# A change to a kernel

A Trainium2 kernel in raw Bass. Each change is traced through the code before it is run; then its result is given, and at the end why.

## The inputs

From the reference program:

~~~python
D_MODEL = 1024
BATCH = 1
SEQ = 256
DEPTH = 1
CHUNK = 64
Q_BLOCK = 2 * CHUNK
SB_HEADS = 8
SB_HEAD_DIM = 64
SB_WIDTH = SB_HEADS * SB_HEAD_DIM
SSM_GROUP = 16
SSM_WIDTH = 512
SSM_GROUPS = SSM_WIDTH // SSM_GROUP
SSM_STATE = 64
PLE_DIM = 256
N_EXPERTS = 32
TOP_K = 4
D_FF = D_MODEL
SWIGLU_LIMIT = 7.0
SWIGLU_ALPHA = 1.702
MOE_BLOCK = 256
EPS = 1e-6
IN_COLS = 3 * SB_WIDTH + SSM_WIDTH + 2 * D_MODEL
kernel_name = "hybrid_stickbreak_s5_moe_ple"
_drawn_inputs = setup_inputs
def setup_inputs(seed: int = 0) -> dict:
    key = jax.random.key(seed)
    ks = iter(jax.random.split(key, 40))
    f32 = jnp.float32
    L = DEPTH
    def nrm(shape, scale):
        return jax.random.normal(next(ks), shape, f32) * scale
    def gain(shape):
        return 1.0 + 0.05 * jax.random.normal(next(ks), shape, f32)
    n_idx = jnp.arange(SSM_STATE, dtype=f32)
    return {
        "x": nrm((BATCH, SEQ, D_MODEL), 1.0),
        "p": nrm((DEPTH, BATCH, SEQ, PLE_DIM), 1.0),
        "g_mix": gain((L, D_MODEL)),
        "w_in": nrm((L, D_MODEL, IN_COLS), D_MODEL ** -0.5),
        "g_q": gain((L, SB_HEAD_DIM)),
        "g_k": gain((L, SB_HEAD_DIM)),
        "w_attn_branch": nrm((L, SB_WIDTH, D_MODEL), SB_WIDTH ** -0.5),
        "a_re": -0.5 + nrm((L, SSM_GROUPS, SSM_STATE), 0.01),
        "a_im": math.pi * n_idx + nrm((L, SSM_GROUPS, SSM_STATE), 0.01),
        "log_dt": jax.random.uniform(next(ks), (L, SSM_GROUPS), f32,
                                     math.log(1e-3), math.log(1e-1)),
        "b_re": nrm((L, SSM_GROUPS, SSM_STATE, SSM_GROUP), (2 * SSM_GROUP) ** -0.5),
        "b_im": nrm((L, SSM_GROUPS, SSM_STATE, SSM_GROUP), (2 * SSM_GROUP) ** -0.5),
        "c_re": nrm((L, SSM_GROUPS, SSM_GROUP, SSM_STATE), (2 * SSM_STATE) ** -0.5),
        "c_im": nrm((L, SSM_GROUPS, SSM_GROUP, SSM_STATE), (2 * SSM_STATE) ** -0.5),
        "d_skip": gain((L, SSM_WIDTH)),
        "w_glu": nrm((L, SSM_WIDTH, 2 * D_MODEL), SSM_WIDTH ** -0.5),
        "b_glu": nrm((L, 2 * D_MODEL), 0.01),
        "w_out": nrm((L, D_MODEL, D_MODEL), D_MODEL ** -0.5),
        "g_ffn": gain((L, D_MODEL)),
        "w_router": nrm((L, D_MODEL, N_EXPERTS), D_MODEL ** -0.5),
        "b_router": nrm((L, N_EXPERTS), 0.01),
        "w_up": nrm((L, N_EXPERTS, D_MODEL, 2 * D_FF), D_MODEL ** -0.5),
        "b_up": nrm((L, N_EXPERTS, 2 * D_FF), 0.01),
        "w_down": nrm((L, N_EXPERTS, D_FF, D_MODEL), D_FF ** -0.5),
        "b_down": nrm((L, N_EXPERTS, D_MODEL), 0.01),
        "g_ple_gate": gain((L, D_MODEL)),
        "w_ple_gate": nrm((L, D_MODEL, D_MODEL), D_MODEL ** -0.5),
        "w_ple_proj": nrm((L, PLE_DIM, D_MODEL), PLE_DIM ** -0.5),
        "g_ple_post": gain((L, D_MODEL)),
    }
def setup_inputs(seed=0):
    import zlib
    import numpy as np
    out = dict(_drawn_inputs(seed))
    spreads = {}
    factors = {'g_q': 2.717,
     'g_k': 3.195,
     'a_re': 8.0,
     'b_re': 3.043,
     'b_im': 3.704,
     'b_glu': 5.382,
     'b_up': 8.0,
     'b_down': 8.0,
     'g_ple_gate': 6.874}
    for name, (base, spread) in spreads.items():
        noise = np.random.default_rng([zlib.crc32(name.encode()), seed]).standard_normal(out[name].shape)
        drawn = base * np.exp(spread * noise) if base else spread * noise
        out[name] = __import__('jax').numpy.asarray(drawn.astype(out[name].dtype))
    for name, factor in factors.items():
        out[name] = (out[name] * factor).astype(out[name].dtype)
    return out
~~~

## The kernel

This version passes the check below. Parts that the changes do not touch are left out, as marked.

~~~python
from contextlib import ExitStack
import concourse.bass as bass
from concourse import mybir
P = 128
HALF = P // 2
BANK = 512
NBANKS = 8
F32 = mybir.dt.float32
BF16 = mybir.dt.bfloat16
I32 = mybir.dt.int32
ALU = mybir.AluOpType
ACT = mybir.ActivationFunctionType
AX = mybir.AxisListType.X
EPS = 1e-6
# ... lines 15 to 26 left out
CAP = 64
EARLY_GATES = 1
# ... lines 29 to 40 left out
def order_of_banks():
    def x(blk):
        return [f"x{4 * blk + j}" for j in range(4)]
    jobs = ["ht0", "ht1", "gm", "rs0", "ht2", "ht3", "rs1", "par", "q0", "q1", "par2", "k0", "k1", "v0", "qt0", "qt1", "kt0", "kt1", "v1"]
    jobs += ["bt0", "bt1", "ct0", "ct1", "u0", "z0", "z1", "u1", "z2", "z3", "z4", "z5", "o0", "g0", "z6", "z7", "o1"]
# ... lines 46 to 52 stand in the diff
                 w_glu, b_glu, w_out, g_ffn, w_router, b_router, w_up, b_up, w_down, b_down,
                 g_ple_gate, w_ple_gate, w_ple_proj, g_ple_post, out):
    _, SEQ, D = x.shape
    PLE = p.shape[3]
# ... lines 57 to 59 left out
    E = w_router.shape[2]
    F = w_down.shape[2]
    DH = g_q.shape[1]
    H = w_attn.shape[1] // DH
    TB = SEQ // P
    DT = D // P
    WT = W // P
# ... lines 67 to 69 left out
    BANKS = order_of_banks()
    with ExitStack() as ctx:
        def sem(name):
            return ctx.enter_context(nc.semaphore(name))
        def sb(name, cols, dt=F32):
            return ctx.enter_context(nc.sbuf_tensor(name, [P, cols], dt))
        PLACES, PLACE = 9, 4096
        ring = sb("ring", PLACES * PLACE)
        arena = sb("arena", 14848)
        ident = sb("ident", P)
# ... lines 80 to 87 left out
        bank = [ctx.enter_context(nc.psum_tensor(f"bank{i}", [P, BANK], F32)) for i in range(NBANKS)]
        def area(at, *dims):
            n = 1
            for d in dims:
                n *= d
            ap = ring[:, at:at + n] if at < PLACES * PLACE else arena[:, at - PLACES * PLACE:at - PLACES * PLACE + n]
            if len(dims) == 2:
                return ap.rearrange("p (a b) -> p a b", a=dims[0])
            if len(dims) == 3:
                return ap.rearrange("p (a b c) -> p a b c", a=dims[0], b=dims[1])
            return ap
        def spread(ap, n):
            return ap.unsqueeze(2).broadcast_to([ap.shape[0], ap.shape[1], n])
        A_TC, A_Q, A_K, A_QT, A_KT, A_X, A_HT, A_V, A_UT, A_OT, A_GY, A_GATE, A_BT, A_CT = (
# ... lines 102 to 114 left out
        GATE = area(A_GATE, 2 * DT, SEQ)
# ... lines 116 to 118 left out
        SOFT = area(A_Q, 4, 384)
# ... lines 120 to 128 left out
        B_BAR = area(A_GATE + 1024, 2, TILES, 2 * GC)
        C_RAW = area(A_GATE + 2048, 2, WT, N)
        C_MASK = area(A_GATE + 2560, 2, WT, P)
        S5 = area(A_GATE + 3584, 32, TILES)
        PR = area(A_OT, P)
        LDT = area(A_OT + 128, 2)
        SZ = area(A_X, 4, SEQ)
# ... lines 136 to 142 stand in the diff
        ACTT = area(A_V + 3072, WT, P)
        Y = area(A_V + 2048, 512)
        WSEL = area(A_V + 3584, TB, P)
        WSELT = area(A_V + 3840, TB, P)
        BUP = area(A_V, 512)
        BUP_IN = area(A_V + 2048, 2 * 512)
        ACTS = area(A_V + 2048, 3, 512)
        SELF = area(A_BT + 2048, CAP)
        PLEV = area(A_X, TB, D)
        GPOST = area(A_BT, D)
        PIN = area(A_BT + 1024, TB, PLE)
        PT_IN = area(A_BT + 1024, PLE // P, SEQ)
        BDOWN = area(A_BT + 1536, 512)
# ... lines 156 to 164 left out
        WR = area(R0 + 612, DT, E)
# ... lines 166 to 173 left out
        P_DSKIP, P_BGLU, P_GQ, P_GK = 0, 4, 20, 21
# ... lines 175 to 178 left out
        SSQ = small[:, 112:120]
# ... lines 180 to 193 left out
        TABLE = small[:, 284:285]
# ... lines 195 to 198 left out
        ONES = small[:, 448:576]
        full = [sem(f"full{i}") for i in range(NBANKS)]
        free = [sem(f"free{i}") for i in range(NBANKS)]
        arrived = [sem(f"arrived{i}") for i in range(PLACES)]
# ... lines 203 to 209 stand in the diff
                 "pg_sig fin_set stored dve_step act_step pool_step").split()
        S = {n: sem(n) for n in names}
        moe_names = ("sel_set wsel_set pick_set wt_full wt_set gx_full xs_set up_g up_u g_set sig_set act_set at_full "
                     "at_set y_full y_set sc_full sc_add dve_step").split()
        M = {n: sem("e_" + n) for n in moe_names}
        W_ORDER = [("in", i) for i in range(8)] + [("attn", 0)] + [("glu", 0), ("glu", 1)] + [("out", 0), ("out", 1)]
        EARLY = (7, 2, 3, 4, 5, 6)
# ... lines 217 to 226 stand in the diff
            return ring[:, i * PLACE:(i + n) * PLACE]
# ... lines 228 to 235 stand in the diff
                for c in range(PER_EXPERT if n < E else 2):
                    if not (n < E and c % 2 and together(n, c - 1)):
                        count[spot(n, c)] += 1
                        last[n, c] = count[spot(n, c)]
            return last, count
        LOAD, LOADS = loads()
        PER_PERIOD = [sum(spot(n, c) == i for n, c in LOAD if FIRST <= n < FIRST + PERIOD) for i in range(PLACES)]
# ... lines 243 to 246 left out
        def weight(key, a):
            return place(TURN[key][0]).rearrange("p (a n) -> p a n", a=a)
        def expert_source(e, c, n=1):
            one = slice(e, e + 1) if isinstance(e, int) else bass.ds(e, 1)
            if c < 4:
                rows, k = w_up[0, one, 4 * P * (c // 2):4 * P * (c // 2 + 1), :], 2
            else:
                rows, k = w_down[0, one, :, :], 4
# ... lines 255 to 258 left out
        def wait_full(eng, job):
            eng.wait_ge(full[BANKS[job][0]], BANKS[job][1] + 1)
        def release(ins, job):
            return ins.then_inc(free[BANKS[job][0]], 1)
        def released(eng, job):
            eng.wait_ge(free[BANKS[job][0]], BANKS[job][1] + 1)
        def ps(job):
            return bank[BANKS[job][0]]
# ... lines 267 to 295 left out
        GX, UG, UU, WTB, ATB, YB = 0, 1, 2, 3, 4, 5
# ... lines 297 to 300 left out
        PARTS = [(0, slice(0, 512), GX), (0, slice(512, D), 6), (1, slice(0, 512), 7), (1, slice(512, 768), UG),
# ... lines 302 to 306 left out
        def later_rows():
            rows = [(PR2[P_DSKIP:P_DSKIP + WT, :], d_skip[0].rearrange("(k p) -> k p", p=P)),
# ... lines 309 to 313 left out
        def _(sp):
            for t in range(TB):
                sp.dma_start(X[:, t, :], x[0, t * P:(t + 1) * P, :]).then_inc(S[f"x_in_{t}"], 16)
# ... lines 317 to 325 left out
            def load(at, src):
                sp.dma_start(place(at).rearrange("p (a n) -> p a n", a=src.shape[1]), src).then_inc(arrived[at], 16)
            def load_rows(at, src, n=1):
                sp.dma_start(place(at, n), src).then_inc(arrived[at], 16)
            held = {}
            for key in W_ORDER:
                at = TURN[key][0]
                if at in held:
                    wait_full(sp, held[at])
                src = source(key)
                if key == ("in", 0):
                    half = place(at).rearrange("p (a n) -> p a n", a=DT)
                    sp.dma_start(half[:, 0:DT // 2, :], src[:, 0:DT // 2, :]).then_inc(S["half_in"], 16)
                    sp.dma_start(half[:, DT // 2:, :], src[:, DT // 2:, :]).then_inc(arrived[at], 16)
                    for to, row in later_rows():
                        sp.dma_start(to, row).then_inc(S["later_in"], 16)
# ... lines 342 to 344 left out
                if key == ("in", 1):
                    sp.wait_ge(S["b_zero"], 1)
                    for r, src in enumerate((b_re, b_im)):
                        for q in range(2):
                            sp.dma_start(B_RAW[q * N:(q + 1) * N, r, :, q * GC:(q + 1) * GC],
                                         src[0].rearrange("(t q) n c -> q n t c", q=2)[q]).then_inc(S["bc_in"], 16)
                    for r, src in enumerate((c_re, c_im)):
# ... lines 352 to 363 stand in the diff
                    sp.wait_ge(READ[c + 3], n - 1)
                else:
                    sp.wait_ge(READ[c - 3], n)
            def load_piece(n, like, c):
                left(n, c)
                if isinstance(n, int) and (n, c) in HALVES:
                    for h, sem in enumerate((S[HALVES[n, c]], arrived[spot(n, c)])):
                        cols = slice(h * PLACE // 2, (h + 1) * PLACE // 2)
                        sp.dma_start(place(spot(n, c))[:, cols], expert_source(n, c)[:, cols]).then_inc(sem, 16)
# ... lines 373 to 392 left out
            for c, at in enumerate(GATE_AT):
                left(E, c)
                sp.dma_start(place(at), w_ple_gate[0, 4 * P * c:4 * P * (c + 1), :].rearrange("(p k) n -> p (k n)", p=P)).then_inc(
                    arrived[at], 16)
            sp.wait_ge(S["flag_set"], 1)
            crowd = sp.value_load(flag[0:1, 0:1], min_val=0, max_val=SEQ)
            with sp.If(crowd > CAP):
                sp.wait_ge(M["y_full"], E)
                with sp.Fori(0, E) as e:
                    with sp.Fori(0, PASSES) as j:
                        n = E + e * PASSES + j
                        for c in range(PER_EXPERT):
                            sp.wait_ge(READ[c], n)
                            load_rows(OVER[c], expert_source(e, c))
            for i, (t, cols, _) in enumerate(PARTS):
                sp.wait_ge(S["fin_set"], i + 1)
                sp.dma_start(out[0, t * P:(t + 1) * P, cols], X2[:, t, cols]).then_inc(S["stored"], 16)
            sp.wait_ge(S["stored"], 16 * len(PARTS))
        @block.gpsimd
        def _(pool):
# ... lines 413 to 429 left out
            pool.memset(area(A_GATE, 2 * TILES * 2 * GC), 0.0).then_inc(S["b_zero"], 1)
# ... lines 431 to 434 left out
            for i in range(TILES):
# ... lines 436 to 439 left out
                for s, table in enumerate((COS, SIN)):
                    pool.tensor_tensor(pairs(BACK[:, j, s, :]), pairs(ROT[:, i % 3, :]),
                                       table[:, i:i + 1, :].broadcast_to([P, 2, SEQ]), ALU.mult).then_inc(S["back_set"], 1)
            wait_full(pool, "g7")
            for t in range(TB):
                pool.dma_start(X2[:, t, :], x[0, t * P:(t + 1) * P, :]).then_inc(S["x_again"], 16)
            released(pool, "y3")
# ... lines 447 to 460 stand in the diff
            act.dma_start(GM[0:DT, :], g_mix[0].rearrange("(k p) -> k p", p=P)).then_inc(S["gain_mix_in"], 16)
            act.dma_start(LDT[32:48, :], log_dt[0].rearrange("(t q) -> t q", q=2)).then_inc(S["dt_in"], 16)
            for at, src in poles():
                act.dma_start(at, src).then_inc(S["params_in"], 16)
            act.wait_ge(S["ident_set"], 1)
            act.activation(RSTD[:, 0:TB], ident[:, 0:TB], ACT.Sqrt)
            for t in range(TB):
                act.wait_ge(S[f"x_in_{t}"], 16)
                act.activation(X_SQ[:, t, :], X[:, t, :], ACT.Square, accum_out=SSQ[:, t:t + 1]).then_inc(S["x_sq"], 1)
            for t in range(TB):
                act.wait_ge(S["x_ms"], t + 1)
                act.activation(RSTD[:, t:t + 1], SSQ[:, t:t + 1], ACT.Sqrt).then_inc(S["x_root"], 1)
            for i, job in enumerate(("q0", "q1", "k0", "k1")):
                wait_full(act, job)
                act.activation(SQ[:, i, :], ps(job)[:, :], ACT.Square).then_inc(S["head_sq"], 1)
# ... lines 476 to 481 left out
            act.activation(HSQ, HSQ, ACT.Sqrt).then_inc(S["head_root"], 1)
# ... lines 483 to 528 left out
            early = GATE[:, 0:2 * EARLY_GATES, :]
            act.activation(early, early, ACT.Sigmoid).then_inc(S["early_gates_set"], 1)
# ... lines 531 to 535 left out
            for i in range(DT):
                wait_full(act, f"glu{i}")
                if i >= 4:
                    act.wait_ge(S["mixed_set"], i - 3)
                act.activation(SZ[:, i % 4, :], ps(f"glu{i}")[:, SEQ:2 * SEQ], ACT.Sigmoid,
                               bias=PAR2[:, P_BGLU + DT + i:P_BGLU + DT + i + 1]).then_inc(S["sz_set"], 1)
            act.wait_ge(S["mixed_set"], DT)
            act.dma_start(GFFN.rearrange("p (c k) -> p c k", k=4),
                          g_ffn[0].rearrange("(c p k) -> p c k", p=P, k=4)).then_inc(S["gain_in"], 16)
            act.dma_start(GROUT.rearrange("p (c k) -> p c k", k=2),
                          g_ffn[0].rearrange("(c p k) -> p c k", p=P, k=2)).then_inc(S["router_in"], 16)
            act.dma_start(WR.rearrange("p (c k) n -> p c k n", k=2),
                          w_router[0].rearrange("(c p k) n -> p c k n", p=P, k=2)).then_inc(S["router_in"], 16)
# ... lines 549 to 556 stand in the diff
                act.activation(BUP[rows, :].rearrange("p (m j) -> p m j", j=4),
# ... lines 558 to 565 stand in the diff
                act.wait_ge(S["x2_ms"], t + 1)
                act.activation(RSTD[:, 2 + t:3 + t], SSQ[:, 2 + t:3 + t], ACT.Sqrt).then_inc(S["x2_root"], 1)
                act.wait_ge(S["x2_normal"], t + 1)
                cs = slice(0, 2 - t)
                act.activation(XN[:, t, :].rearrange("p (c k m) -> p c k m", c=2, k=4)[:, cs],
                               X2[:, t, :].rearrange("p (c m k) -> p c k m", c=2, k=4)[:, cs],
                               ACT.Copy, scale=RSTD[:, 2 + t:3 + t]).then_inc(S["xn_set"], 1)
            def cast(t, i):
                if i:
                    act.wait_ge(S[f"rest_set_{t}"], i)
                else:
                    act.wait_ge(S["xn_set"], t + 1)
# ... lines 578 to 592 stand in the diff
            for t in range(TB):
                act.activation(GATES[:, t, :], LOGIT[:, t, 0:E], ACT.Exp, bias=NTOP[:, t:t + 1]).then_inc(S["exp_set"], 1)
            cast(1, 1)
            cast(1, 2)
# ... lines 597 to 622 left out
            act.activation(PRT, PSQ[:, 0:TB], ACT.Sqrt).then_inc(S["pp_root"], 1)
# ... lines 624 to 650 left out
        def _(dve):
            st = Steps(dve, S["dve_step"])
            T = lambda i: S5[:, i, :]
            def ts(*a):
                return st.link(dve.tensor_scalar(*a))
# ... lines 656 to 659 left out
            def mean_plus_eps(ap, n):
                return dve.tensor_scalar(ap, ap, 1.0 / n, EPS, ALU.mult, ALU.add)
# ... lines 662 to 820 left out
            for i in range(DT):
                job = f"glu{i}"
                z = SZ[:, i % 4, :]
                dve.wait_ge(S["sz_set"], i + 1)
                release(dve.scalar_tensor_tensor(z, ps(job)[:, 0:SEQ], PAR2[:, P_BGLU + i:P_BGLU + i + 1], z,
                                                 ALU.add, ALU.mult), job)
                released(dve, job)
# ... lines 828 to 833 stand in the diff
            tt(EYES[:, 0:E], EYES[:, 0:E], EYES2, ALU.add)
            dve.wait_ge(S["slots_set"], 1)
            st.did(dve.tensor_copy(SLOT, SLOT_I))
# ... lines 837 to 839 left out
            def rest(i):
                dve.wait_ge(M["gx_full"], 1)
                dve.wait_ge(S["cast_set"], i + 1)
                dve.tensor_tensor(XN[:, 1, :], XN[:, 1, :], XB[1][:, i, :], ALU.subtract).then_inc(S["rest_set_1"], 1)
# ... lines 844 to 854 left out
            def pick(m, e):
                dve.tensor_copy(PICK, EYES[:, at(e)].broadcast_to([P, CAP])).then_inc(m["pick_set"], 1)
            pick(M, 0)
            def add_output(job, t, cols):
                wait_full(dve, job)
                part = X2[:, t, cols]
                release(dve.tensor_tensor(part, part, ps(job)[:, 0:cols.stop - cols.start], ALU.add), job)
            def turned(job, t, k0, n):
                wait_full(dve, job)
                release(dve.tensor_copy(H2T[:, k0:k0 + n, t * P:(t + 1) * P], pairs(ps(job)[:, 0:n * P], n)), job)
            def choose(t):
                wait_full(dve, f"lg{t}")
# ... lines 867 to 872 left out
                dve.tensor_tensor(CHOSEN[:, t, :], LEFT[:, t, 0:E], LOGIT[:, t, 0:E],
                                  ALU.not_equal).then_inc(S["chosen_set"], 1)
            def ranked(t):
                wait_full(dve, f"rk{t}")
                dve.wait_ge(S["chosen_set"], t + 1)
                release(dve.scalar_tensor_tensor(RANK[:, t, 0:E], ps(f"rk{t}")[:, 0:E], 1.0, CHOSEN[:, t, :],
                                                 ALU.add, ALU.mult), f"rk{t}")
# ... lines 880 to 907 stand in the diff
            dve.wait_ge(S["x2_normal"], 2)
            dve.tensor_scalar(XN[:, 1, 512:].rearrange("p (k m) -> p k m", k=4),
                              X2[:, 1, 512:].rearrange("p (m k) -> p k m", k=4),
                              RSTD[:, 3:4], None, ALU.mult).then_inc(S["xn_half"], 1)
# ... lines 912 to 922 left out
            last.then_inc(S["top_set"], 1)
# ... lines 924 to 950 left out
            def add_up(m, n, last=False):
                for q in range(4):
                    t, c = divmod(q, 2)
                    dve.wait_ge(m["sc_full"], n * 4 + q + 1)
                    part = X2[:, t, 512 * c:512 * (c + 1)]
# ... lines 956 to 1031 left out
        def _(pe):
            I = ident[:, :]
            def take(job):
                at, use = BANKS[job]
                if use:
                    pe.wait_ge(free[at], use)
                return bank[at]
            def done(ins, job):
                return ins.then_inc(full[BANKS[job][0]], 1)
            def arrive(key):
                at, use = TURN[key]
                pe.wait_ge(arrived[at], 16 * (use + 1))
# ... lines 1044 to 1121 left out
            def s5_in(blk):
                bs = [take(f"x{4 * blk + j}") for j in range(4)]
                for r in range(2):
                    for j in range(4):
                        rows = slice(32 * j, 32 * j + 32)
# ... lines 1127 to 1140 left out
            for s in range(PAIRS + 2):
                if s < PAIRS:
                    zs = [take(f"z{2 * s + q}") for q in range(2)]
                    for k, (lo, n) in enumerate(((0, SEQ), (P, P))):
                        for q in range(2):
                            rows = slice(DH * q, DH * (q + 1))
# ... lines 1147 to 1153 left out
                if 1 <= s <= PAIRS:
                    for h in (2 * s - 2, 2 * s - 1):
                        b, sp = ps(f"z{h}"), SOFT[:, h % 4, :]
# ... lines 1157 to 1159 left out
                        pe.matmul(b[:, SEQ:SEQ + P], neg_tri[:, :], sp[:, SEQ:], start=False, stop=True,
                                  skip_group_check=True).then_inc(S["cum_full"], 1)
# ... lines 1162 to 1207 left out
            for i in range(DT):
                b = take(f"glu{i}")
                for h in range(2):
                    m = i + DT * h
                    for k in range(WT):
                        if i == 0 and h == 0:
                            pe.wait_ge(S["gelu_set"], k + 1)
# ... lines 1215 to 1239 stand in the diff
                for k in range(n):
# ... lines 1241 to 1251 stand in the diff
                for w in range(2):
                    for h in range(2):
                        rows = slice(E * (2 * w + h), E * (2 * w + h + 1))
                        pe.matmul(bank[UG + w][HALF * h:HALF * (h + 1), :], PICK[rows, :], BUP[rows, :], start=True, stop=False)
            def gather_first(t, ds):
                for d in ds:
                    to = bank[GX if d < 4 else YB][:, CAP * (d % 4):CAP * (d % 4 + 1)]
                    if t == 0:
                        for part in range(3):
                            pe.matmul(to, XB[0][:, part, P * d:P * (d + 1)], SELB[:, 0, :],
                                      start=(d % 4 == 0 and part == 0), stop=False, skip_group_check=True)
                    else:
                        last = pe.matmul(to, XN[:, 1, P * d:P * (d + 1)], SELF, start=False, stop=True, skip_group_check=True)
                return last if t else None
# ... lines 1266 to 1306 stand in the diff
            pe.wait_ge(S["chosen_set"], 2)
            done(pe.matmul(b_rk[:, 0:E], tri_b[:, :], CHOSEN[:, 1, :], start=False, stop=True), "rk1")
            vacant(YB)
            gather_first(0, range(4, DT))
            pe.wait_ge(M["sel_set"], 1)
            pe.wait_ge(S["xn_set"], 2)
            gather_first(1, range(4)).then_inc(S["gx_half"], 1)
            pe.wait_ge(S["xn_half"], 1)
# ... lines 1315 to 1320 left out
            def gather(m, n):
                pe.wait_ge(m["sel_set"], n + 1)
                for d in range(DT):
                    for i in range(3 * TB):
                        part, t = divmod(i, TB)
                        last = pe.matmul(bank[GX][:, CAP * d:CAP * (d + 1)], XB[t][:, part, P * d:P * (d + 1)], SELB[:, t, :],
                                         start=(i == 0), stop=(i == 3 * TB - 1))
                last.then_inc(m["gx_full"], 1)
            def chunk(at, c):
                return place(at).rearrange("p (a n) -> p a n", a=2 if c < 4 else 4)
            def up(m, n, piece_in, beside=None, first=False):
                if first:
                    pe.wait_ge(S["xs_half"], 1)
                else:
                    pe.wait_ge(m["xs_set"], n + 1)
                for c in range(4):
                    if first and c == 2:
                        pe.wait_ge(m["xs_set"], n + 1)
                    halves = isinstance(n, int) and (n, c) in HALVES
                    if halves:
                        pe.wait_ge(S[HALVES[n, c]], 16)
                    piece = chunk(spot(n, c) if halves else piece_in(c), c)
                    for k in (2 * c, 2 * c + 1):
                        if halves and k == 2 * c + 1:
                            piece_in(c)
                        for w in range(2):
                            for h in range(2):
                                columns = piece[:, k % 2, F * w:F * (w + 1)].rearrange("p (m h j) -> p h m j", h=2, j=4)
                                last = pe.matmul(bank[UG + w][HALF * h:HALF * (h + 1), :].rearrange("p (m j) -> p m j", j=4),
                                                 XS[:, k, :], columns[:, h, :, :], start=False, stop=(k == DT - 1))
                            if k == DT - 1:
                                last.then_inc(m[("up_g", "up_u")[w]], 1)
                    if c < 3:
                        last.then_inc(READ[c], 1)
                    if beside is not None:
                        beside(c)
            def turn_ahead(i, alone=False):
                for k in (2 * i, 2 * i + 1):
                    rows = X2[:, :, 512 * (k // 4):512 * (k // 4 + 1)].rearrange("p t (m k) -> p t k m", k=4)
# ... lines 1360 to 1364 left out
            def scatter_turned():
                for i in range(4):
                    for k in (2 * i, 2 * i + 1):
                        rows = slice(HALF * (k // 4), HALF * (k // 4 + 1))
                        last = pe.matmul(bank[XT3B[i]][:, SEQ * (k % 2):SEQ * (k % 2 + 1)],
                                         Y[rows, :].rearrange("p (m k) -> p k m", k=4)[:, k % 4, :],
                                         WSELT[rows, :, :].rearrange("p t n -> p (t n)"), start=False, stop=True,
                                         skip_group_check=True)
                    last.then_inc(S["xt3_full"], 1)
            def down(m, n, piece_in, bias_of_next=True, bias_too=False):
                if bias_too:
                    pe.wait_ge(S["pp_set"], 2 * TB)
                    pe.wait_ge(S["gt_set"], 1)
                pe.wait_ge(m["act_set"], n + 1)
                rows = ACTS[:, 1, :].rearrange("p (m j) -> p j m", j=4)
                for j in range(4):
                    last = pe.transpose(bank[ATB][:, P * j:P * (j + 1)], rows[:, j, :], I)
                last.then_inc(m["at_full"], 1)
                pe.wait_ge(m["wsel_set"], n + 1)
                for t in range(TB):
                    last = pe.transpose(bank[WTB][:, P * t:P * (t + 1)], WSEL[:, t, :], I)
                last.then_inc(m["wt_full"], 1)
                if isinstance(n, int) and n == E - 1:
                    turn_ahead(3)
                pe.wait_ge(m["at_set"], n + 1)
                for h in range(2):
                    halves = isinstance(n, int) and (n, 4 + h) in HALVES
                    if halves:
                        pe.wait_ge(S[HALVES[n, 4 + h]], 16)
                    piece = chunk(spot(n, 4 + h) if halves else piece_in(4 + h), 4 + h)
                    for j in range(4):
                        if halves and j == 2:
                            piece_in(4 + h)
                        for c in range(2):
                            last = pe.matmul(bank[YB][HALF * c:HALF * (c + 1), :], ACTT[:, j, HALF * h:HALF * (h + 1)],
                                             piece[:, j, 512 * c:512 * (c + 1)],
                                             start=(h == 0 and j == 0), stop=(h == 1 and j == 3))
                    last.then_inc(READ[4 + h], 1)
                if bias_of_next:
                    up_bias(m, n + 1)
                pe.wait_ge(m["wt_set"], n + 1)
                pe.wait_ge(m["y_set"], n + 1)
                if isinstance(n, int) and n == E - 1:
                    scatter_turned()
                for q in range(4):
                    t, c = divmod(q, 2)
                    rows = slice(HALF * c, HALF * (c + 1))
                    if bias_too:
                        own = slice(E * q, E * (q + 1))
                        pe.matmul(bank[SCATTER[q]][:, :], GT[own, t, :], BDOWN[own, :], start=True, stop=False)
                    at = (SCATTER_LAST if isinstance(n, int) and n == E - 1 else SCATTER)[q]
                    pe.matmul(bank[at][:, :], WSELT[rows, t, :], Y[rows, :], start=not bias_too,
                              stop=True).then_inc(m["sc_full"], 1)
            def ring_piece(like, g=0):
                def arrive_at(c):
                    at = spot(like, c)
                    if (like, c) in LOAD:
                        pe.wait_ge(arrived[at], g * (16 * PER_PERIOD[at]) + 16 * LOAD[like, c])
                    return at
                return arrive_at
            def over_piece(passed):
                def arrive_at(c):
                    at = OVER[c]
                    pe.wait_ge(arrived[at], passed * 16 + 16 * (LOADS[at] + 1))
                    return at
                return arrive_at
            def embeddings(c):
                if c == 0:
                    pe.wait_ge(M["sc_add"], 4 * ASIDE)
                    pe.wait_ge(S["ple_in"], 32)
# ... lines 1435 to 1449 left out
                else:
                    pe.wait_ge(S["down_bias_in"], 16 * 4)
# ... lines 1452 to 1461 left out
            def period(g, aside=False):
                for j in range(FIRST, FIRST + PERIOD):
                    n = g * PERIOD + j
                    here = ring_piece(j, g)
                    now = aside and j == FIRST
                    up(M, n, here, beside=embeddings if now else None)
                    gather(M, n + 1)
                    down(M, n, here, bias_too=now)
            with pe.Fori(0, (ASIDE - FIRST) // PERIOD) as g:
                period(g)
# ... lines 1472 to 1480 stand in the diff
            for i in range(3):
                turn_ahead(i)
            down(M, E - 1, ring_piece(E - 1), bias_of_next=False)
# ... lines 1484 to 1499 left out
            def gate(part, ks):
                t, cols, at = PARTS[part]
                if part == 4:
                    pe.wait_ge(M["sc_add"], 4 * (E - 1) + 1)
                for k in ks:
                    if part == 0 and k % 4 == 0:
                        pe.wait_ge(S["xt3_set"], 1 + k // 4)
                        pe.wait_ge(arrived[GATE_AT[k // (DT // 2)]], 16 * LOAD[E, k // (DT // 2)])
# ... lines 1508 to 1541 left out
~~~

## The check

Each version is built for the chip and then run in the instruction-level simulator with its race detector on. The run must end, and the outputs must be finite and agree with the reference within bounds. A version can fail by a data race, a semaphore race, a deadlock, NaN or inf, wrong values, a read of memory that it has not written, or a refusal by the build. The simulator fills memory that was never written with NaN and refuses most reads of bytes that still belong to an earlier tile. The race detector takes semaphore waits and drains, with what follows from them, as order. Queue order serves between TensorE's matmuls and transposes, except in the row-tile case below; on another engine it does not order a compute instruction's write after an earlier compute instruction's read, whatever the distance. It also counts as data races, when nothing orders them, two engines on one PSUM bank and 32-partition quadrant, reads included; two matmuls from different row tiles of one tiling mode into one bank and quadrant; and two Pool instructions in which different Q7 cores both read or both write the same 16 partitions, the cores being counted from each operand's start partition. A wait on an engine's compute instruction covers its earlier compute instructions. Most reads of SBUF or PSUM bytes last written under another tensor's name are refused, padding included.

## Change 1, to the kernel above

~~~diff
--- before.py
+++ after.py
@@ -46,7 +46,7 @@
     jobs += ["o2", "g1", "o3", *x(0), "g2", *x(1), "g3", "y0", "g4", *x(2), "g5", "y1", "g6", *x(3), "g7", "y2"]
     jobs += ["a0", "a1", "a2", "y3", "a3"]
     jobs += [f"glu{i}" for i in range(8)]
-    jobs += ["out0", "out1", "out2", "xt0", "xt1", "out3", "xt2", "lg0", "rk0", "out4", "xt3", "xt4", "lg1", "rk1"]
+    jobs += ["outa", "outb", "outc", "xt0", "xt1", "out3", "xt2", "lg0", "rk0", "out4", "xt3", "xt4", "lg1", "rk1"]
     lead = -len(jobs) % NBANKS
     return {name: ((i + lead) % NBANKS, i // NBANKS) for i, name in enumerate(jobs)}
 def hybrid_layer(nc, x, p, g_mix, w_in, g_q, g_k, w_attn, a_re, a_im, log_dt, b_re, b_im, c_re, c_im, d_skip,
@@ -136,7 +136,11 @@
         X2 = area(A_HT, TB, D)
         XN = area(A_V + 2048, TB, D)
         JUNK = area(A_V + 3072, D)
-        H2T = area(A_QT, DT, SEQ)
+        H2T = area(A_X, DT, SEQ)
+        OUT_W = [[ring[:, PLACE * at:PLACE * (at + 1)].rearrange("p (j a n) -> p j a n", j=2, a=4)[:, j] for j in range(2)]
+                 for at in (6, 7)]
+        W_SUM = [area(A_Q, 4, 512), area(A_Q + 2048, 4, 512), OUT_W[1][0], area(A_BT, 4, 512)]
+        M_SUM = [area(A_GATE + 2048 + at, 4, P) for at in (0, 512, 1536, 1024)]
         XB = [area(at, 1536).bitcast(BF16).rearrange("p (s d) -> p s d", s=3) for at in (A_GATE + 2048, A_GATE)]
         WPP = area(A_X, PLE // P, D)
         XS = area(A_V + 512, DT, CAP)
@@ -203,7 +207,7 @@
         names = ("x_in_0 x_in_1 half_in gain_mix_in params_in later_in dt_in bc_in ident_set odd_set b_zero x_sq x_ms x_root x_normal dt_rows angle_set "
                  "sine_set turn_set bbar_set pool_tables_set head_sq head_ms head_ms_all head_root heads_set "
                  "abs_set soft_set sp_set cum_full early_gates_set back_set gelu_set sz_set mixed_set x_again "
-                 "x2_sq x2_ms x2_root x2_normal xn_set xn_half router_in router_set slots_set top_set exp_set chosen_set sel_first_set "
+                 "x2_sq x2_ms x2_root x2_normal xn_set xn_half w_sum m_sum prod_full prod_read router_in router_set slots_set top_set exp_set chosen_set sel_first_set "
                  "gx_half xs_half cnt_full flag_set gates_ready "
                  "down_bias_in gain_in gate_gain_in cast_set cast_first_set rest_set_0 rest_set_1 up_bias_in up_bias_set post_in ple_in pp_ms pp_root "
                  "pt_full pt_set pp_full pp_set gt_full gt_set over_done late_0 late_1 late_2 xt3_late xt3_again xt3_read xt3_again_set x3_set x3_sq x3_ms x3_root xt3_full xt3_set pg_full "
@@ -217,10 +221,10 @@
         TURN = {k: (EARLY[i % 6], i // 6) for i, k in enumerate(W_ORDER)}
         PER_EXPERT = 6
         FIRST, PERIOD = 3, 3
-        LAST = FIRST + (E - 1 - FIRST) // PERIOD * PERIOD
+        LAST = FIRST + 8 * PERIOD
         ASIDE = FIRST + 3 * PERIOD
         LAST_READ = {("in", 3): "u1", ("in", 0): "q1", ("in", 1): "k1", ("in", 2): "v1", ("attn", 0): "a3",
-                     ("glu", 0): "glu7", ("glu", 1): "glu7", ("out", 0): "out2", ("out", 1): "out4"}
+                     ("glu", 0): "glu7", ("glu", 1): "glu7", ("out", 0): "out4", ("out", 1): "out4"}
         LAST_READ.update({("in", 4 + i): f"g{2 * i + 1}" for i in range(4)})
         READ = {c: sem(f"read{c}") for c in (0, 1, 2, 4)} | {3: M["up_u"], 5: M["y_full"]}
         def place(i, n=1):
@@ -228,8 +232,8 @@
         def spot(n, c):
             return (PER_EXPERT * n + c) % PLACES
         def together(n, c):
-            return FIRST <= n < LAST and spot(n, c) < PLACES - 1
-        HALVES = {(LAST, 3): "late_0", (E - 1, 3): "late_1", (E - 1, 5): "late_2"}
+            return FIRST <= n <= LAST and spot(n, c) < PLACES - 1
+        HALVES = {(E - 2, 3): "late_0", (E - 1, 3): "late_1", (E - 1, 5): "late_2"}
         def loads():
             last, count = {}, [sum(at == i for at, _ in TURN.values()) for i in range(PLACES)]
             for n in range(E + 1):
@@ -352,12 +356,18 @@
                         sp.dma_start(C_RAW[:, r, :, :],
                                      src[0].rearrange("(b g) c n -> (g c) b n", b=WT)).then_inc(S["bc_in"], 16)
             released(sp, "y3")
-            for i in range(PLACES):
+            for i in (0, 1, 2, 3, 4, 5, 6, 8, 7):
                 at = spot(0, i)
-                if at in held:
+                if at == TURN["out", 0][0]:
+                    sp.wait_ge(S["prod_full"], 2)
+                    sp.wait_ge(S["w_sum"], 4)
+                elif at == TURN["out", 1][0]:
+                    sp.wait_ge(S["prod_full"], 6)
+                elif at in held:
                     wait_full(sp, held[at])
                 elif at == PLACES - 1:
-                    wait_full(sp, "lg1")
+                    sp.wait_ge(S["prod_full"], 4)
+                    sp.wait_ge(S["w_sum"], 4)
                 load_rows(at, expert_source(i // PER_EXPERT, i % PER_EXPERT))
             def left(n, c):
                 if c < 3:
@@ -447,14 +457,28 @@
             wait_full(pool, "a3")
             for g in range(4):
                 rows = slice(E * g, E * (g + 1))
-                pool.dma_start(BDOWN[rows, :], b_down[0, :, 512 * (g % 2):512 * (g % 2 + 1)]).then_inc(S["down_bias_in"], 16)
                 pool.dma_start(BUP_IN[rows, :], b_up[0, :, F * (g // 2):F * (g // 2 + 1)]).then_inc(S["up_bias_in"], 16)
-            pool.dma_start(GPOST, g_ple_post[0:1, :].broadcast_to([P, D])).then_inc(S["post_in"], 16)
-            pool.wait_ge(S["mixed_set"], DT)
             pool.iota(SLOT_I, [[1, SEQ]], base=1, channel_multiplier=0).then_inc(S["slots_set"], 1)
+            for c in range(2):
+                at, use = TURN["out", c]
+                pool.wait_ge(arrived[at], 16 * (use + 1))
+            pool.tensor_tensor(W_SUM[0], OUT_W[1][0], OUT_W[0][0], ALU.subtract).then_inc(S["w_sum"], 1)
+            pool.wait_ge(S["w_sum"], 1)
+            pool.tensor_tensor(W_SUM[1], OUT_W[1][1], W_SUM[0], ALU.subtract).then_inc(S["w_sum"], 1)
+            pool.tensor_tensor(W_SUM[2], OUT_W[1][1], OUT_W[1][0], ALU.subtract).then_inc(S["w_sum"], 1)
+            pool.wait_ge(S["w_sum"], 3)
+            pool.tensor_tensor(W_SUM[3], OUT_W[0][1], W_SUM[1], ALU.subtract).then_inc(S["w_sum"], 1)
             for i in range(2):
                 pool.wait_ge(S["cast_first_set"], i + 1)
                 pool.tensor_tensor(XN[:, 0, :], XN[:, 0, :], XB[0][:, i, :], ALU.subtract).then_inc(S["rest_set_0"], 1)
+            wait_full(pool, "lg1")
+            pool.dma_start(WPP, w_ple_proj[0].rearrange("(k p) n -> p k n", p=P)).then_inc(S["ple_in"], 16)
+            wait_full(pool, "out4")
+            pool.dma_start(PIN, p[0, 0].rearrange("(t p) n -> p t n", p=P)).then_inc(S["ple_in"], 16)
+            for g in range(4):
+                rows = slice(E * g, E * (g + 1))
+                pool.dma_start(BDOWN[rows, :], b_down[0, :, 512 * (g % 2):512 * (g % 2 + 1)]).then_inc(S["down_bias_in"], 16)
+            pool.dma_start(GPOST, g_ple_post[0:1, :].broadcast_to([P, D])).then_inc(S["post_in"], 16)
         @block.scalar
         def _(act):
             st = Steps(act, S["act_step"])
@@ -549,8 +573,6 @@
             act.dma_start(BROUT, b_router[0:1, :].broadcast_to([P, E])).then_inc(S["router_in"], 16)
             act.dma_start(GPLE.rearrange("p (c k) -> p c k", k=4),
                           g_ple_gate[0].rearrange("(c p k) -> p c k", p=P, k=4)).then_inc(S["gate_gain_in"], 16)
-            act.dma_start(WPP, w_ple_proj[0].rearrange("(k p) n -> p k n", p=P)).then_inc(S["ple_in"], 16)
-            act.dma_start(PIN, p[0, 0].rearrange("(t p) n -> p t n", p=P)).then_inc(S["ple_in"], 16)
             act.wait_ge(S["up_bias_in"], 16 * 4)
             for g in range(4):
                 rows = slice(E * g, E * (g + 1))
@@ -558,8 +580,8 @@
                                BUP_IN[rows, :].rearrange("p (m h j) -> p h m j", h=2, j=4)[:, g % 2, :, :],
                                ACT.Copy).then_inc(S["up_bias_set"], 1)
             act.wait_ge(S["up_bias_set"], 4)
-            def squared(t, job, cols, to):
-                released(act, job)
+            act.activation(TABLE, ident[:, 0:1], ACT.Sqrt)
+            def squared(t, cols, to):
                 act.activation(JUNK[:, cols], X2[:, t, cols], ACT.Square,
                                accum_out=SSQ[:, to:to + 1]).then_inc(S["x2_sq"], 1)
             def normal(t):
@@ -578,15 +600,21 @@
                     if t:
                         act.wait_ge(S["xn_half"], 1)
                 act.activation(XB[t][:, i, :], XN[:, t, :], ACT.Copy).then_inc(S[("cast_first_set", "cast_set")[t]], 1)
-            released(act, "out0")
-            squared(0, "out1", slice(0, D), 2)
+            released(act, "outb")
+            squared(0, slice(0, 512), 4)
+            released(act, "outc")
+            squared(0, slice(512, D), 2)
             normal(0)
+            act.wait_ge(S["prod_full"], 5)
             cast(0, 0)
-            squared(1, "out2", slice(0, 512), 3)
+            act.wait_ge(S["prod_read"], 4)
+            squared(1, slice(512, D), 3)
+            released(act, "out3")
+            squared(1, slice(0, 256), 6)
             cast(0, 1)
-            squared(1, "out3", slice(512, 768), 6)
             cast(0, 2)
-            squared(1, "out4", slice(768, D), 7)
+            released(act, "out4")
+            squared(1, slice(256, 512), 7)
             normal(1)
             cast(1, 0)
             act.wait_ge(S["top_set"], 1)
@@ -828,6 +856,14 @@
                 tt(z, z, GATE[:, DT + i, :], ALU.mult)
                 dve.tensor_tensor(GATE[:, i, :], GATE[:, i, :], z, ALU.add).then_inc(S["mixed_set"], 1)
             dve.wait_ge(S["mixed_set"], DT)
+            early = [GATE[:, 0:4, P * t:P * (t + 1)] for t in range(TB)]
+            late = [GATE[:, 4:DT, P * t:P * (t + 1)] for t in range(TB)]
+            dve.tensor_tensor(M_SUM[0], early[1], late[1], ALU.add).then_inc(S["m_sum"], 1)
+            dve.wait_ge(S["m_sum"], 1)
+            dve.tensor_tensor(M_SUM[1], M_SUM[0], early[0], ALU.subtract).then_inc(S["m_sum"], 1)
+            dve.tensor_tensor(M_SUM[2], early[0], early[1], ALU.subtract).then_inc(S["m_sum"], 1)
+            dve.wait_ge(S["m_sum"], 2)
+            dve.tensor_tensor(M_SUM[3], late[0], M_SUM[1], ALU.subtract).then_inc(S["m_sum"], 1)
             st.did(dve.memset(EYES[:, E:], 0.0))
             st.did(dve.tensor_tensor(EYES[:, 0:E], ident[:, 0:E], ident[:, E:2 * E], ALU.add))
             tt(EYES2, ident[:, 2 * E:3 * E], ident[:, 3 * E:], ALU.add)
@@ -880,28 +916,41 @@
                 released(dve, f"rk{t}")
                 return dve.tensor_scalar(SELF if t else SELB[:, 0, :], SLOT[:, 0:CAP], RANK[:, t, 0:1], None, ALU.is_equal)
             dve.wait_ge(S["x_again"], 16 * TB)
-            add_output("out0", 0, slice(0, 512))
-            add_output("out1", 0, slice(512, D))
+            def add_product(t, c, job, full_by):
+                dve.wait_ge(S["prod_full"], full_by)
+                part = X2[:, t, 512 * c:512 * (c + 1)]
+                return dve.tensor_tensor(part, part, ps(job)[:, :], ALU.add)
+            add_product(0, 0, "outa", 1).then_inc(S["prod_read"], 1)
+            dve.wait_ge(S["prod_read"], 1)
+            release(add_product(0, 0, "outb", 2), "outb")
+            add_product(1, 1, "outc", 3).then_inc(S["prod_read"], 1)
+            add_product(0, 1, "outa", 4).then_inc(S["prod_read"], 1)
+            dve.wait_ge(S["prod_read"], 3)
+            release(add_product(0, 1, "outc", 5), "outc")
             dve.wait_ge(S["router_in"], 16 * 3)
             dve.tensor_tensor(WR, WR, spread(GROUT, E), ALU.mult).then_inc(S["router_set"], 1)
             dve.wait_ge(S["x2_sq"], 1)
-            mean_plus_eps(SSQ[:, 2:3], D).then_inc(S["x2_ms"], 1)
+            ts(SSQ[:, 4:5], SSQ[:, 4:5], D * EPS, None, ALU.add)
+            dve.wait_ge(S["x2_sq"], 2)
+            dve.tensor_scalar(SSQ[:, 2:3], SSQ[:, 2:3], SSQ[:, 4:5], 1.0 / D, ALU.add, ALU.mult).then_inc(S["x2_ms"], 1)
             dve.wait_ge(S["x2_root"], 1)
             dve.reciprocal(RSTD[:, 2:3], RSTD[:, 2:3]).then_inc(S["x2_normal"], 1)
-            add_output("out2", 1, slice(0, 512))
+            add_product(1, 1, "outa", 6).then_inc(S["prod_read"], 1)
+            release(add_product(1, 0, "outa", 6), "outa")
             turned("xt0", 0, 0, 4)
             turned("xt1", 0, 4, 4)
-            add_output("out3", 1, slice(512, 768))
-            dve.wait_ge(S["x2_sq"], 3)
+            released(dve, "outa")
+            add_output("out3", 1, slice(0, 256))
+            dve.wait_ge(S["x2_sq"], 4)
             ts(SSQ[:, 6:7], SSQ[:, 6:7], SSQ[:, 3:4], D * EPS, ALU.add, ALU.add)
             dve.wait_ge(S["x2_normal"], 1)
             choose(0)
-            turned("xt2", 1, 0, 4)
-            turned("xt3", 1, 4, 2)
+            turned("xt2", 1, 4, 4)
+            turned("xt3", 1, 0, 2)
             ranked(0).then_inc(S["sel_first_set"], 1)
-            add_output("out4", 1, slice(768, D))
-            turned("xt4", 1, 6, 2)
-            dve.wait_ge(S["x2_sq"], 4)
+            add_output("out4", 1, slice(256, 512))
+            turned("xt4", 1, 2, 2)
+            dve.wait_ge(S["x2_sq"], 5)
             dve.tensor_scalar(SSQ[:, 3:4], SSQ[:, 7:8], SSQ[:, 6:7], 1.0 / D, ALU.add, ALU.mult).then_inc(S["x2_ms"], 1)
             dve.wait_ge(S["x2_root"], 2)
             dve.reciprocal(RSTD[:, 3:4], RSTD[:, 3:4]).then_inc(S["x2_normal"], 1)
@@ -1215,25 +1264,14 @@
                         last = pe.matmul(b[:, SEQ * h:SEQ * (h + 1)], weight(("glu", k // 2), 2)[:, k % 2, P * m:P * (m + 1)],
                                          GY[:, k, :], start=(k == 0), stop=(k == WT - 1))
                 done(last, f"glu{i}")
-            def output(i):
-                t, c = divmod(i, 2)
-                b = take(f"out{i}")
-                arrive(("out", c))
-                for k in range(DT):
-                    if i == 0:
-                        pe.wait_ge(S["mixed_set"], k + 1)
-                    last = pe.matmul(b[:, :], GATE[:, k, t * P:(t + 1) * P], weight(("out", c), DT)[:, k, :],
-                                     start=(k == 0), stop=(k == DT - 1))
-                done(last, f"out{i}")
-            def output_half(h, ks):
-                job = f"out{3 + h}"
-                b = take(job) if ks[0] == 0 else ps(job)
-                cols = slice(SEQ * h, SEQ * (h + 1))
+            def product(job, of, w, ks=range(4), start=False, stop=True, cols=slice(0, 512)):
+                b = ps(job)[:, 0:cols.stop - cols.start]
                 for k in ks:
-                    last = pe.matmul(b[:, 0:SEQ], GATE[:, k, P:2 * P], weight(("out", 1), DT)[:, k, cols],
-                                     start=(k == 0), stop=(k == DT - 1))
-                if ks[-1] == DT - 1:
-                    done(last, job)
+                    last = pe.matmul(b, of[:, k, :], w[:, k, cols], start=start and k == 0, stop=stop and k == 3,
+                                     skip_group_check=True)
+                return last
+            def quarter(j, t):
+                return GATE[:, 4 * j:4 * (j + 1), P * t:P * (t + 1)]
             def turn(job, t, k0, n):
                 b = take(job)
                 rows = X2[:, t, :].rearrange("p (c m k) -> p c k m", c=DT // 2, k=2)
@@ -1241,11 +1279,12 @@
                     c, j = divmod(k0 + k, 2)
                     last = pe.transpose(b[:, P * k:P * (k + 1)], rows[:, c, j, :], I)
                 done(last, job)
-            def logits(t, ks):
-                b = take(f"lg{t}") if ks[0] == 0 else ps(f"lg{t}")
+            def logits(t, ks, first=False, stop=False):
+                b = take(f"lg{t}") if first else ps(f"lg{t}")
                 for k in ks:
-                    last = pe.matmul(b[:, 0:E], H2T[:, k, t * P:(t + 1) * P], WR[:, k, :], start=(k == 0), stop=(k == DT - 1))
-                if ks[-1] == DT - 1:
+                    last = pe.matmul(b[:, 0:E], H2T[:, k, t * P:(t + 1) * P], WR[:, k, :], start=(first and k == ks[0]),
+                                     stop=(stop and k == ks[-1]))
+                if stop:
                     done(last, f"lg{t}")
             def up_bias(m, n):
                 pe.wait_ge(m["pick_set"], n + 1)
@@ -1266,41 +1305,60 @@
             def vacant(*banks):
                 for i in banks:
                     pe.wait_ge(free[i], sum(1 for at, _ in BANKS.values() if at == i))
-            output(0)
-            output(1)
-            output(2)
-            released(pe, "out0")
-            released(pe, "out1")
+            take("outa")
+            arrive(("out", 0))
+            pe.wait_ge(S["mixed_set"], 4)
+            product("outa", quarter(0, 0), OUT_W[0][0], start=True).then_inc(S["prod_full"], 1)
+            take("outb")
+            pe.wait_ge(S["mixed_set"], DT)
+            product("outb", quarter(1, 0), OUT_W[0][1], start=True).then_inc(S["prod_full"], 1)
+            take("outc")
+            pe.wait_ge(S["w_sum"], 2)
+            pe.wait_ge(S["m_sum"], 2)
+            product("outc", M_SUM[0], W_SUM[0], start=True).then_inc(S["prod_full"], 1)
+            pe.wait_ge(S["prod_read"], 1)
+            product("outa", M_SUM[1], W_SUM[1]).then_inc(S["prod_full"], 1)
+            pe.wait_ge(S["prod_read"], 2)
+            pe.wait_ge(S["m_sum"], 4)
+            arrive(("out", 1))
+            product("outc", M_SUM[3], OUT_W[1][1]).then_inc(S["prod_full"], 1)
+            pe.wait_ge(S["prod_read"], 3)
+            pe.wait_ge(S["w_sum"], 4)
+            product("outa", M_SUM[2], W_SUM[2]).then_inc(S["prod_full"], 1)
+            released(pe, "outb")
+            released(pe, "outc")
             turn("xt0", 0, 0, 4)
             turn("xt1", 0, 4, 4)
-            output_half(0, range(DT))
+            take("out3")
+            done(product("out3", quarter(1, 1), W_SUM[3], start=True, cols=slice(0, 256)), "out3")
             pe.wait_ge(S["router_set"], 1)
             released(pe, "xt0")
             released(pe, "xt1")
-            logits(0, range(DT))
-            released(pe, "out2")
-            turn("xt2", 1, 0, 4)
-            output_half(1, range(4))
+            logits(0, range(DT), first=True, stop=True)
+            pe.wait_ge(S["prod_read"], 4)
+            turn("xt2", 1, 4, 4)
+            take("out4")
+            product("out4", quarter(1, 1), W_SUM[3], ks=(0, 1), start=True, cols=slice(256, 512))
             released(pe, "out3")
-            turn("xt3", 1, 4, 2)
-            output_half(1, (4, 5))
+            turn("xt3", 1, 0, 2)
+            product("out4", quarter(1, 1), W_SUM[3], ks=(2,), cols=slice(256, 512))
             pe.wait_ge(S["chosen_set"], 1)
             done(pe.matmul(take("rk0")[:, 0:E], tri_b[:, :], CHOSEN[:, 0, :], start=True, stop=True), "rk0")
             released(pe, "xt2")
-            logits(1, range(4))
-            output_half(1, (6, 7))
+            logits(1, range(4, DT), first=True)
+            done(product("out4", quarter(1, 1), W_SUM[3], ks=(3,), cols=slice(256, 512)), "out4")
             released(pe, "xt3")
-            logits(1, (4, 5))
+            logits(1, (0, 1))
             b_rk = take("rk1")
             pe.matmul(b_rk[:, 0:E], ones_b[:, :], CHOSEN[:, 0, :], start=True, stop=False)
             released(pe, "out4")
-            turn("xt4", 1, 6, 2)
+            turn("xt4", 1, 2, 2)
             vacant(GX)
             pe.wait_ge(S["sel_first_set"], 1)
             pe.wait_ge(S["cast_first_set"], 3)
             gather_first(0, range(4))
             released(pe, "xt4")
-            logits(1, (6, 7))
+            logits(1, (2, 3), stop=True)
             vacant(UG, UU)
             pe.wait_ge(S["up_bias_set"], 4)
             up_bias(M, 0)
@@ -1472,9 +1530,10 @@
             period((ASIDE - FIRST) // PERIOD, True)
             with pe.Fori((ASIDE - FIRST) // PERIOD + 1, (LAST - FIRST) // PERIOD) as g:
                 period(g)
-            up(M, LAST, ring_piece(LAST))
-            gather(M, LAST + 1)
-            down(M, LAST, ring_piece(LAST))
+            for n in range(LAST, E - 1):
+                up(M, n, ring_piece(n))
+                gather(M, n + 1)
+                down(M, n, ring_piece(n))
             crowd = pe.value_load(flag[0:1, 0:1], min_val=0, max_val=SEQ)
             up(M, E - 1, ring_piece(E - 1))
             pe.wait_ge(M["sc_add"], 4 * (E - 1))
~~~

### Trace

1. The hunks in order.
 - Jobs `out0..out2` become `outa outb outc`; the list length is unchanged.
 - `H2T` moves from `A_QT` to `A_X`. New views `OUT_W`, `W_SUM` (at `A_Q`, inside place 7, at `A_BT`) and `M_SUM` (`A_GATE+2048..4096`).
 - New semaphores `w_sum m_sum prod_full prod_read`.
 - `LAST` becomes 27; `LAST_READ`, `together` and `HALVES` follow.
 - SP loads the places in the order 0..6, 8, 7, with new waits.
 - Pool loses its `mixed_set` wait, computes four weight sums, and issues `WPP`, `PIN`, `BDOWN` and `GPOST` late.
 - ACT loses two DMAs and gets new `squared` calls.
 - DVE computes the four `M_SUM` and calls `add_product`.
 - PE replaces `output`/`output_half` by `product`, reorders the logits, and runs experts 27..30 unrolled.

2. Is the algebra right? Let A[t][j] be `quarter(j,t)` and B[j][c] be `OUT_W[c][j]`. `TURN` puts ("out",0), index 11, at EARLY[5]=6 and ("out",1), index 12, at EARLY[0]=7, which matches `for at in (6, 7)`. The weight sums are T1=B12-B11, T2=B22-T1, T3=B22-B12, and B21-T2. The M sums are S1=A21+A22, S2=S1-A11, S3=A11-A21, S4=A12-S2. This is Winograd's scheme: `outa` holds P1, then P1+P6, then P1+P6+P7; `outc` holds P5, then P5+P3. X2[0,0] gets P1+P2; X2[0,1] gets (P1+P6)+(P5+P3); X2[1,1] gets P5 and then U3; X2[1,0] gets U3 plus A22·(B21-T2). All four are correct.

3. Do accumulation and bank access hold? `start=True` stands only on the first product in each bank, and the Trainium skill's PSUM page says a later matmul without `first_mm` adds where the bit is set, so P6 adds onto P1. P6 waits for `prod_read` 1, P3 for 2 and P7 for 3, each after the DVE read of that bank. DVE waits for `prod_full` 1, 2, 3, 4, 5, 6. No collision is left here.

4. Are the sums ordered? Pool waits for `w_sum` 1 before it reads `W_SUM[0]` and overwrites `OUT_W[1][0]`, and for 3 before the last sum reads `W_SUM[1]`. PE waits for `w_sum` 2 or 4 and `m_sum` 2 or 4. `XB[0]` covers `M_SUM` 0, 1 and 3 (offsets 2048..3584); `cast(0, 0)` follows `act.wait_ge(S["prod_full"], 5)`, after P5, P6 and P3. `XB[1]` over `GATE` is written after `released(act, "out4")`. Closed.

5. SP overwrites: place 6 waits for `prod_full` 2 and `w_sum` 4. Place 7 waits for `prod_full` 6, which follows PE's own `w_sum` 4. Place 8 waits for `prod_full` 4 and `w_sum` 4; the old `lg1` wait there guarded the old `H2T`, so `A_Q` appears to lie in place 8. `WPP` on the new `H2T` waits for `lg1`; `PIN`, `BDOWN` and `GPOST` on `W_SUM[3]` wait for `out4`. The address of `SLOT_I` is left out, so whether the dropped `mixed_set` wait matters to the iota cannot be settled.

6. Is the norm complete? ACT's `x2_sq` counts are 1 and 2 for t=0 and 3, 4, 5 for t=1. DVE waits for 1, 2, 4, 5. `ts` goes through `st.link`, which must wait after the instruction: the printed `tt(z, z, GATE[...])` is followed by a bare `tensor_tensor` that reads z. So `SSQ[:, 4:5]` is ready as a scalar operand. The `JUNK` columns for t=1 are disjoint, and those for t=0 are covered by `x2_ms`.

7. Expert loop: (27-3)/3 = 8 periods. The first Fori runs g=0..2, then period 3, then g=4..7, which ends at n=7·3+5=26. The static experts are 27..30, then 31. Every expert appears once on PE. `(E - 2, 3)` is (30, 3), the same as before. The SP body at 373 to 392 and the expert loops of the other engines are left out.

8. Now the bank bookkeeping. `wait_full` is `eng.wait_ge(full[BANKS[job][0]], BANKS[job][1] + 1)`, so it counts every earlier job on that bank. The only printed increment is in `done`. Job counts: 19, then 17 (36), then 28 (64), then 5 (69), then 8 (77), then 14, so 91. `lead` = -91 mod 8 = 5. So `outa` is i=77, bank 2, use 9; `outb` bank 3, use 9; `outc` bank 4, use 9; `xt0` bank 5; `xt1` bank 6; `out3` bank 7; `xt2` bank 0; `lg0` bank 1; `rk0` bank 2, use 10; `out4` bank 3, use 10; `xt3` bank 4, use 10.

9. Who increments `full` for `outa`, `outb` and `outc`? The old `output(i)` ended in `done(last, f"out{i}")`. The new lines are `product("outa", ...).then_inc(S["prod_full"], 1)`, the same for `outb`, and for `outc` twice. None is wrapped in `done`, and `product` itself only returns `last`. Only `out3` and `out4` have `done(product(...), ...)`. Could left-out code make this up? The new names occur only in diff lines, and left-out lines are unchanged from a version in which `done` was called for these three jobs. So full[2], full[3] and full[4] are each one short.

10. The `free` side: each of the three is released once (`release(add_product(1, 0, "outa", 6), "outa")` and the two others), so `take("rk0")`, `take("out4")` and the take of `xt3` (wait `free` ≥ 10) go through. Only `full` falls short.

11. Following it. DVE passes `xt0`, `xt1` (banks 5, 6), `out3` (7), `choose(0)` on `lg0` (1) and `xt2` (0), whose counts are unaffected. Then `turned("xt3", 1, 0, 2)` waits for full[4] ≥ 11. Uses 0..8 gave 9 and `xt3`'s own `done` makes 10. No later job uses bank 4 (`xt4` is bank 5, `lg1` 6, `rk1` 7), so 11 does not come from the list. DVE stops there.

12. The rest. PE goes on through `rk0` (`chosen_set` 1 came from `choose(0)`) and the end of `out4`, then blocks at `released(pe, "xt3")`, a release DVE would give. ACT blocks at `released(act, "out4")`, Pool at `wait_full(pool, "lg1")`, and SP soon on expert reads. Even past `xt3`, `rk0` would want full[2] ≥ 11 with 10, and `out4` the same on bank 3.

13. Ranking: the missing `full` increments stop DVE on every schedule, before any expert runs. The `SLOT_I` placement and the left-out expert loops are only possible faults. The forecast is a hang, with DVE waiting for `xt3` on bank 4 and the other engines waiting on DVE.

Verdict before the run: it deadlocks (chance of passing: 4 in 100).

### Result

The version deadlocked.

~~~text
DeadlockException: Deadlock detected!
simulate(): machine quiescent with 20 timeline(s) still parked — deadlock:
  The program has branches, so an instruction said to be still to come may never run.
  Core 0: DVE is stuck at I-1514 (TensorCopy, kernel.py:900): full4 (Sem104) is 10 and must be >= 11. Everything found on this core that adds to it has run; PE I-2733 (Matmult, kernel.py:1280) is the last in program order.
  Core 0: SP is stuck at I-108 (DMACopy, kernel.py:333): read0 (Sem242) is 0 and must be >= 1. PE I-2815 (Matmult, kernel.py:1407) would add 1, but comes 57 i
~~~

## Trying a fix

Steps 9 and 11 found this: `full4` is 10 where `xt3` asks 11, because `outc` marks only `prod_full`. `outa` and `outb` leave `rk0` and `out4` equally short. `wait_full` must skip such earlier uses; counting there keeps each product at one printed increment.

~~~diff
--- before.py
+++ after.py
@@ -262,5 +262,7 @@
         PASSES = TB * P // CAP - 1
         def wait_full(eng, job):
-            eng.wait_ge(full[BANKS[job][0]], BANKS[job][1] + 1)
+            at, use = BANKS[job]
+            unmarked = sum(BANKS[o][0] == at and BANKS[o][1] < use for o in ("outa", "outb", "outc"))
+            eng.wait_ge(full[at], use + 1 - unmarked)
         def release(ins, job):
             return ins.then_inc(free[BANKS[job][0]], 1)
~~~

Banks 2, 3 and 4 now ask 10 for `rk0`, `out4` and `xt3`, exactly what each job's own `done` brings; other banks and earlier jobs keep their counts, and `free` is untouched. The three products stay guarded by `prod_full`. The main risk is a fault that the stop hid: the unprinted place of `SLOT_I`, or an expert loop in left-out code that does not match the new `LAST`. A pass is somewhat more likely than not. Chance of passing: 66 in 100.

The patched version passed the check.

The run confirms the corrected counts for `xt3`, `rk0` and `out4`, and no hidden fault showed in the simulator; the patched version was not run on a chip. The patch cures the fault, adds no wait and keeps every product. It gives up one mark per job: `wait_full` on `outa`, `outb` or `outc` would count an increment that those jobs never make. The other place for the cure is `done` on each bank's last product. The waits for those three products then move to `full`, and the remaining `prod_full` waits are renumbered.

## Why change 1 failed

`wait_full` takes a job's place in the bank table as the number of increments that came before it. So each listed job must raise `full` once, or the count must leave it out. Before the change `output` and `output_half` kept this by ending each job in `done`. The rule comes from the code. A chip would hang as well (not run): the Trainium skill's page on debugging hangs names unsatisfiable semaphore waits as a cause.

The trace in hindsight. The trace's forecast was right, by the real cause. Step 9 decided it by asking who raises `full` for the three renamed jobs; steps 8 and 11 supplied the bank and the counts. Recounted, the job totals of step 8, the five `x2_sq` counts of step 6 and experts 27 to 30 of step 7 hold.

Step 5's placing of `A_Q` in place 8, step 6's reading of `st.link` and step 7's unseen expert loops rested on left-out lines. The patched version keeps the new place of the iota and the new `LAST`, and it passed, so both doubts are settled for the simulator only. The waits for `rk0` and `out4` on banks 2 and 3, which step 12 says would also starve, were not reached in the failing run.

To carry over. When a job that stands in a per-bank use table gets a new completion semaphore, check that it still raises the table's counter once, or that the table's count leaves it out. The wait that starves may belong to the next job on that bank, not to the one changed.
